# A change to a kernel

A Trainium2 kernel in raw Bass. Each change is traced through the code before it is run; then its result is given, and at the end why.

## The inputs

From the reference program:

~~~python
D_MODEL = 1024
BATCH = 1
SEQ = 256
DEPTH = 2
N_MIXERS = 2
N_ATTN_LAYERS = (DEPTH + 1) // 2
N_SSM_LAYERS = DEPTH // 2
HEAD_DIM = 64
N_HEADS = D_MODEL // (2 * HEAD_DIM)
Q_BLOCK = 128
REL_BUCKETS = 32
REL_MAX_DIST = 128
GROUP_CH = 16
GROUPS = D_MODEL // GROUP_CH
SSM_STATE = 64
SSM_CHUNK = 128
D_FF = 2816
FFN_RESIDUAL = 0.5
PLE_DIM = 256
N_NORMS = 8
RMS_EPS = 1e-6
NEG_INF = -1e30
DEPTH_2 = 1
N_Q_HEADS = 8
N_KV_HEADS = 2
WINDOW = 128
ATT_BLOCK = 128
N_BUCKETS = 32
MAX_DISTANCE = 128
REC_HEADS = 4
REC_KEY_DIM = 128
REC_VAL_DIM = 128
REC_CHUNK = 64
EPS = 1e-6
ATT_Q_W = N_Q_HEADS * HEAD_DIM
ATT_KV_W = N_KV_HEADS * HEAD_DIM
REC_K_W = REC_HEADS * REC_KEY_DIM
REC_V_W = REC_HEADS * REC_VAL_DIM
IN_W = ATT_Q_W + 2 * ATT_KV_W + 2 * REC_K_W + 2 * REC_V_W + 2 * D_MODEL
_drawn_inputs = setup_inputs
def setup_inputs(seed=0):
    out = dict(first_inputs(seed))
    for name, value in second_inputs(seed + 1).items():
        if name != "x":
            out[name + "_2"] = value
    return out
def setup_inputs(seed=0):
    import zlib
    import numpy as np
    out = dict(_drawn_inputs(seed))
    spreads = {}
    factors = {'ssm_lam_re': 64.0,
     'ssm_b_re': 2.856,
     'ssm_b_im': 2.865,
     'ssm_c_re': 2.846,
     'ssm_c_im': 2.875,
     'ssm_b_glu': 8.0,
     'rel_bias_2': 3.139,
     'norm_ffn1_2': 6.564,
     'norm_mix_2': 4.636,
     'attn_sinks_2': 64.0,
     'rec_norm_2': 34.198,
     'norm_ffn2_2': 6.859,
     'norm_ple_2': 64.0,
     'w_ple_gate_2': 2.921}
    for name, (base, spread) in spreads.items():
        noise = np.random.default_rng([zlib.crc32(name.encode()), seed]).standard_normal(out[name].shape)
        drawn = base * np.exp(spread * noise) if base else spread * noise
        out[name] = __import__('jax').numpy.asarray(drawn.astype(out[name].dtype))
    for name, factor in factors.items():
        out[name] = (out[name] * factor).astype(out[name].dtype)
    return out
~~~

## The kernel

This version passes the check below. Parts that the changes do not touch are left out, as marked.

~~~python
import math
from contextlib import ExitStack
import numpy as np
import concourse.bass as bass
from concourse import mybir
D = 1024
S = 256
FF = 2816
NF = FF // 128
U = 2048
HU = U // 2
# ... lines 12 to 18 stand in the diff
NG = 23
MAGIC = 12582912.0
TWO_PI = 6.2831850051879883
FFN_AT = (0, 98, 174, 256, 332, 452)
ATTN_AT, PLE_AT, GLU_AT, MIX_AT = 66, (164, 322, 518), 240, 398
N_HALF = 528
N_SET = 13
POST = (1, 2, 3, 4, 5, 6, 7, 8)
GATED = (4, 6, 8, 12)
PLACED, STORED = 5, 12
# ... lines 29 to 45 stand in the diff
    base = [0]
    for n in per:
# ... lines 48 to 50 left out
n_sq = counts([n + 2 for n in N_SQ1])
n_yg = counts(N_SQ1)
# ... lines 53 to 55 left out
n_gate = counts([2 * int(k in GATED) for k in range(N_SET)])
n_one = counts([1] * N_SET)
n_tr = counts([1 if k == PLACED else 0 if k == STORED else 2 for k in range(N_SET)])
n_ev = counts([0 if k in (PLACED, STORED) else 2 for k in range(N_SET)])
# ... lines 60 to 62 left out
    def wait_ge(self, s, n):
        if self.seen.get(id(s), 0) < n:
            self.seen[id(s)] = n
            self.e.wait_ge(s, n)
class Weave:
# ... lines 68 to 71 left out
    def fill(self, n=1):
        while n and self.tasks:
            t = self.tasks.pop(0)
            if next(t, t) is not t:
                self.tasks.append(t)
                n -= 1
# ... lines 78 to 87 left out
def program(nc, w, rows, cols, pT, b1c, ssm_s, ssm_b, ssm_c, ssm_cc, oh, idn, eo, x, out, scr):
    f32, f32r, i32 = mybir.dt.float32, mybir.dt.float32r, mybir.dt.int32
    ALU, ACT, AX = mybir.AluOpType, mybir.ActivationFunctionType, mybir.AxisListType
    MUL, ADD, SUB, MAX, BYP = ALU.mult, ALU.add, ALU.subtract, ALU.max, ALU.bypass
    ctx = ExitStack()
    with ctx:
        def sb(name, shape, dt=f32):
            return ctx.enter_context(nc.sbuf_tensor(name, shape, dt))
        def sem(name):
            return ctx.enter_context(nc.semaphore(name))
# ... lines 98 to 102 left out
        xhi = sb("xhi", [128, 8, S], f32r)
        xlo = sb("xlo", [128, 8, S], f32r)
        hhi = sb("hhi", [128, 4, S], f32r)
        hlo = sb("hlo", [128, 4, S], f32r)
        wk = sb("wk", [128, 4 * S])
# ... lines 108 to 113 left out
        idt = sb("idt", [128, 128])
# ... lines 115 to 120 left out
        PS = ctx.enter_context(nc.psum_tensor("PS", [128, 8, 512], f32))
# ... lines 122 to 135 left out
        def in128(a):
            return a.rearrange("p (b t) -> p b t", t=128)
# ... lines 138 to 144 left out
        s_raw = [sem(f"s_raw{i}") for i in range(NRAW)]
        s_row = [sem(f"s_row{i}") for i in range(2)]
        l_x = [sem(f"l_x{i}") for i in range(2)]
        l_id, l_b1, l_ct, l_snk, l_lam, l_eo = (sem("l_" + n) for n in ("id", "b1", "ct", "snk", "lam", "eo"))
        l_pr = sem("l_pr")
        l_tab = [sem(f"l_tab{k}") for k in range(2)]
        l_big = [sem(f"l_big{k}") for k in range(2)]
        s_scr = sem("s_scr")
        l_par = sem("l_par")
        l_bc = sem("l_bc")
        l_ca = sem("l_ca")
        l_gb = sem("l_gb")
# ... lines 157 to 162 stand in the diff
        s_phi, s_plo, s_gate, s_gated = (sem(n) for n in ("s_phi", "s_plo", "s_gate", "s_gated"))
        s_g8, s_vv, s_lam, s_lexp, s_qk = (sem(n) for n in ("s_g8", "s_vv", "s_lam", "s_lexp", "s_qk"))
        a_sc, a_add, a_max, a_exp, a_rc, a_at, a_pt, a_aT, a_av, a_sq, a_r, a_on, a_xt, a_oh, a_ol = (
            sem("a_" + n) for n in
            ("sc", "add", "max", "exp", "rc", "at", "pt", "aT", "av", "sq", "r", "on", "xt", "oh", "ol"))
        s_turn, s_aT, s_c0, s_k0, s_k5, s_wT, s_xr, m_gg, m_Sv, m_av2, m_sf = (
            sem(n) for n in ("s_turn", "s_aT", "s_c0", "s_k0", "s_k5", "s_wT", "s_xr", "m_gg", "m_Sv", "m_av2", "m_sf"))
        s_vc, s_gc, s_sin, s_zc, s_zk, s_sp, s_kp, s_kb, s_wt, s_wl, s_cst = (
            sem(n) for n in ("s_vc", "s_gc", "s_sin", "s_zc", "s_zk", "s_sp", "s_kp", "s_kb", "s_wt", "s_wl", "s_cst"))
        s_pt, s_u, s_uv, s_pw, s_z0, s_in, s_st, s_ys, s_gelu, s_ghi, s_glo, s_z1, s_z2, s_sig = (
            sem(n) for n in ("s_pt", "s_u", "s_uv", "s_pw", "s_z0", "s_in", "s_st", "s_ys", "s_gelu", "s_ghi", "s_glo",
                             "s_z1", "s_z2", "s_sig"))
        m_lb, m_lexp, m_aT, m_zero, m_f, m_q, m_aq, m_ak, m_av, m_ii, m_rg, m_sg = (
            sem(n) for n in ("m_lb", "m_lexp", "m_aT", "m_zero", "m_f", "m_q", "m_aq", "m_ak", "m_av", "m_ii", "m_rg", "m_sg"))
# ... lines 177 to 257 left out
        ii = cut(2 * 512).rearrange("p (h n) -> p h n", h=2)
# ... lines 259 to 282 left out
            return a.rearrange("p (g t) -> p g t", t=16)
        def half_(a, u):
# ... lines 285 to 300 stand in the diff
            def weights(v):
                while at[0] <= min((v - 1) // 2 + NRAW, N_HALF // 2 - 1):
                    u = at[0]
                    at[0] += 1
                    if u >= NRAW:
                        q.wait_ge(s_lo, 2 * (u - NRAW) + 2)
                    sp.dma_start(raw[:, u % NRAW, :], w[u]).then_inc(s_raw[u % NRAW], 16)
            def row(i):
                sp.dma_start(gr[:, i % 2, :], rows[i:i + 1, :].to_broadcast([128, D])).then_inc(s_row[i % 2], 16)
            def settle_rows(k):
                weights(LAST[BEFORE[k]] + 4 if k else 3)
                if k in ROW_G1:
                    q.wait_ge(s_yg, n_yg(k, 1))
# ... lines 314 to 317 left out
            def bias_in(k):
                if k:
                    q.wait_ge(s_X, n_x(8, 1))
# ... lines 321 to 327 stand in the diff
                for i, (a, o, n) in enumerate(((0, 0, 256), (256, 128, 128))):
                    src = bass.AP(tensor=scr.tensor, offset=scr.offset + k * 16 * 384 + o, ap=[[1, 128], [384, b_nh[k]], [1, n]])
                    sp.dma_start(big[k][:, :, a:a + n], src).then_inc(l_big[k], 16)
            def ple_in(layer):
                q.wait_ge(s_X, n_x((2, 6, 10)[layer], 1))
                sp.dma_start(pr_t, pT[layer]).then_inc(l_pr, 16)
            sp.dma_start(X[:, 0, :], x[0, 0:128, :]).then_inc(l_x[0], 16)
            row(0)
            sp.dma_start(idt[:, :], idn).then_inc(l_id, 16)
# ... lines 337 to 347 left out
            weights(LAST["v"])
            q.wait_ge(s_xn, n_two(1, 1))
# ... lines 350 to 364 stand in the diff
            weights(LAST["ffn2"] - 1)
            q.wait_ge(s_ys, 1)
# ... lines 367 to 388 left out
        def gpsimd(g):
# ... lines 390 to 400 left out
            def settle(k):
                for h in range(2):
                    if k in POST:
                        q.wait_ge(s_sq, n_sq(k, h, 1))
                        rstd(ms1[k][h], r1[k][h], ss1[k][h], 0, None, 1e-6 / W_OF[k] ** 2, s_r1)
                    q.wait_ge(s_sq, n_sq(k, h))
                    rstd(ms2[k][h], r2[k][h], ss2[k][h], 0, None, 1e-6, s_r2)
# ... lines 408 to 476 left out
        def scalar(a):
            q = Waits(a)
            bg, ahead = Weave(), Ahead()
            def split(v):
                for u in ahead.upto(v):
                    q.wait_ge(s_raw[u // 2 % NRAW], 16 * (u // 2 // NRAW + 1))
                    if u >= NSLOT:
                        q.wait_ge(s_used, u - NSLOT + 1)
                    a.activation(whi[:, u % NSLOT, :], raw[:, u // 2 % NRAW, u % 2 * HU:u % 2 * HU + HU], ACT.Copy).then_inc(s_hi, 1)
            def half_unit(v, n=1):
                split(v + AHEAD)
                bg.fill(n)
            def linear(name, kts, head=1, tail=1, there=None, n_fill=1):
                v0 = LAST[name] - kts + 1
                for ks in groups(kts, head, tail):
                    for k in ks:
                        split(v0 + k + (AHEAD if len(ks) == 1 else 0))
                        if there:
                            there(k)
                    bg.fill(n_fill)
# ... lines 497 to 518 left out
            def evict_hi(k, h):
                if k == STORED:
                    return
                if k == PLACED:
# ... lines 523 to 526 left out
                    for s in range(T):
                        for j in range(2):
                            a.activation(u[32 * s:32 * s + 32, :, j, :], p[32 * j:32 * j + 32, :, :, s], ACT.Copy).then_inc(s_u, 1)
                    return
                for kq in range(2):
                    q.wait_ge(s_tr, n_tr(k, h, kq))
                    p = PS[:, tr_bank(k, h, kq), :].rearrange("p (k t) -> p k t", k=4)
                    a.activation(xhi[:, 4 * kq:4 * kq + 4, 128 * h:128 * h + 128], p, ACT.Copy).then_inc(s_xhi, 1)
            def settle(k, h, mid=-1, end=-1):
                squares(k, h)
                squares2(k, h)
                split(mid)
                evict_hi(k, h)
                split(end)
            def sigmoid(k, h, z):
# ... lines 542 to 567 stand in the diff
                a.activation(phi[:, 0:2, :], pr_t, ACT.Copy).then_inc(s_phi, 1)
            def ple(layer):
                k = (3, 7, 11)[layer]
                v = PLE_AT[layer]
                settle(k, 0, v + 2, v + 3)
                settle(k, 1, v + 5, v + 9)
                for h in range(2):
                    y_ready(q, k + 1, h)
                    sigmoid(k + 1, h, flat(2 * h))
                    settle(k + 1, h, *((v + 10, v + 11), (v + 13, v + 15))[h])
            def heads(i, seen):
                b0, b1, bo = A_BANK[i]
                pr, at, aTi, sc = prs[i], ats[i], aTs[i], scs[i]
                for h in range(i, 8, 2):
                    n = h // 2
# ... lines 583 to 695 left out
            def s5():
                for m in range(2):
# ... lines 698 to 706 left out
                    a.activation(xhi[:, 4 * m:4 * m + 4, :], yg[:, 4 * m:4 * m + 4, :], ACT.Copy).then_inc(s_ghi, 1)
                linear("glu1", 8)
                linear("glu2", 8, tail=6)
                for h in range(2):
                    q.wait_ge(s_z2, h + 1)
                    sigmoid(6, h, xn[:, h, :])
                    v = FFN_AT[3]
                    settle(6, h, *((v, v + 1), (v + 3, v + 5))[h])
            def mixers():
                v0, done = [MIX_AT], set()
                def pair():
                    half_unit(v0[0])
                    half_unit(v0[0] + 1)
                    v0[0] += 2
                    return v0[0]
# ... lines 722 to 768 left out
                def sliding():
                    for j in range(4):
# ... lines 771 to 793 left out
                        q.wait_ge(a_av, 8 + j + 1)
                        a.activation(hhi[:, j, :], PS[:, 6, 0:S], ACT.Copy).then_inc(a_oh, 1)
# ... lines 796 to 801 stand in the diff
                for j in range(2):
                    q.wait_ge(s_used, pair())
                    a.activation(fq[:, 2 * j:2 * j + 2, :], two(4 + n % 2), ACT.Sigmoid).then_inc(m_sf, 1)
                    n += 1
                for j in range(2):
                    q.wait_ge(s_used, pair())
                    a.activation(qq[:, 2 * j:2 * j + 2, :], two(4 + n % 2), ACT.Copy)
                    a.activation(gg[:, 2 * j:2 * j + 2, :], two(4 + n % 2), ACT.Copy).then_inc(m_q, 1)
                    n += 1
                bg.add(recurrence())
                for j in range(2):
                    q.wait_ge(s_used, pair())
                    a.activation(turned(flat4(aq[:, 2 * j:2 * j + 2, :])), in128(PS[:, 4 + n % 2, :]), ACT.Copy).then_inc(m_aq, 1)
                    n += 1
                half_unit(v0[0])
                q.wait_ge(s_used, v0[0] + 1)
                a.activation(ak, PS[:, 4 + n % 2, 0:S], ACT.Copy).then_inc(m_ak, 1)
                n += 1
                half_unit(v0[0] + 1, 0)
                q.wait_ge(s_used, v0[0] + 2)
                a.activation(av, PS[:, 4 + n % 2, 0:S].rearrange("p (h n) -> p h n", h=2), ACT.Copy).then_inc(m_av, 1)
# ... lines 823 to 834 stand in the diff
                        bg.fill()
                    if j in (4, 6):
# ... lines 837 to 850 stand in the diff
                a.activation(xhi[:, 0:4, :], gg, ACT.Copy).then_inc(m_rhi, 1)
                for j in range(8):
                    split(v0[0] + AHEAD)
                    v0[0] += 1
                    if j < 6:
                        q.wait_ge(m_mg, j + 1)
                        a.activation(m_place[j][0], sgm[j][:, 0, :], ACT.Copy).then_inc(m_phi, 1)
                q.wait_ge(s_used, v0[0])
                for j in (6, 7):
                    q.wait_ge(m_mg, j + 1)
                    a.activation(m_place[j][0], sgm[j][:, 0, :], ACT.Copy).then_inc(m_phi, 1)
# ... lines 862 to 895 left out
        def vector(v):
# ... lines 897 to 899 left out
            def split(u0):
                for u in ahead.upto(u0):
                    q.wait_ge(s_hi, u + 1)
                    i = u % NSLOT
                    src = raw[:, u // 2 % NRAW, u % 2 * HU:u % 2 * HU + HU]
                    v.tensor_tensor(wlo[:, i, :], src, whi[:, i, :].bitcast(f32), SUB).then_inc(s_lo, 1)
            def half_unit(u, n=1):
                split(u + AHEAD)
                bg.fill(n)
            def linear(name, kts, head=1, tail=1, there=None, n_fill=1):
                v0 = LAST[name] - kts + 1
                for ks in groups(kts, head, tail):
                    for k in ks:
                        split(v0 + k + (AHEAD if len(ks) == 1 else 0))
                        if there:
                            there(k)
                    bg.fill(n_fill)
# ... lines 917 to 993 left out
            def evict_lo(k, h):
                if k in (PLACED, STORED):
                    return
                for kq in range(2):
                    q.wait_ge(s_xhi, n_ev(k, h, kq))
                    p = PS[:, tr_bank(k, h, kq), :].rearrange("p (k t) -> p k t", k=4)
                    f = (slice(None), slice(4 * kq, 4 * kq + 4), slice(128 * h, 128 * h + 128))
                    v.tensor_tensor(xlo[f], p, xhi[f].bitcast(f32), SUB).then_inc(s_xlo, 1)
            def settle(k, h, mid=-1, end=-1):
                times_g(k, h)
                add_x(k, h)
                norm(k, h)
                split(mid)
# ... lines 1007 to 1027 stand in the diff
                v.tensor_tensor(plo[:, 0:2, :], pr_t, phi[:, 0:2, :].bitcast(f32), SUB).then_inc(s_plo, 1)
            def ple(layer):
                k = (3, 7, 11)[layer]
                u = PLE_AT[layer]
                settle(k, 0, u + 2, u + 3)
                settle(k, 1, u + 5, u + 9)
                for h in range(2):
                    settle(k + 1, h, *((u + 10, u + 11), (u + 13, u + 15))[h])
            def bias_tiles(k):
                for _ in range(6):
                    yield
                nh = b_nh[k]
                q.wait_ge(s_bt, k + 1)
                v.tensor_copy(b_vec[0:nh, :], PS[0:nh, 7, 0:384]).then_inc(s_vec, 1)
# ... lines 1042 to 1045 left out
            def heads(i, seen):
                b0, _, bo = A_BANK[i]
                sc, pr, at = scs[i], prs[i], ats[i]
                for h in range(i, 8, 2):
# ... lines 1050 to 1096 left out
                    hi, lo = o_place[h]
# ... lines 1098 to 1243 left out
            def s5():
# ... lines 1245 to 1282 left out
                for h in range(2):
                    if h:
                        q.wait_ge(s_used, LAST["glu1"] + 1)
                    else:
                        q.wait_ge(s_y, LINEARS.index("glu1") + 1)
# ... lines 1288 to 1290 left out
                for h in range(2):
                    if h:
                        q.wait_ge(s_used, LAST["glu2"] + 1)
                    else:
                        q.wait_ge(s_y, LINEARS.index("glu2") + 1)
                    v.tensor_tensor(xn[:, h, :], flat(2 * h), gb, ADD).then_inc(s_z2, 1)
                    u = FFN_AT[3]
                    settle(6, h, *((u, u + 1), (u + 3, u + 5))[h])
            def mixers():
                v0, done = [MIX_AT], set()
                def pair():
                    half_unit(v0[0])
                    half_unit(v0[0] + 1)
                    v0[0] += 2
# ... lines 1305 to 1410 left out
                def sliding():
                    for j in range(4):
# ... lines 1413 to 1443 left out
                        q.wait_ge(a_oh, 8 + j + 1)
                        v.tensor_tensor(hlo[:, j, :], PS[:, 6, 0:S], hhi[:, j, :].bitcast(f32), SUB).then_inc(a_ol, 1)
# ... lines 1446 to 1451 stand in the diff
                q.wait_ge(m_lb, 1)
                v.tensor_tensor(lb[:, 4:8], p0, lb[:, 0:4], SUB).then_inc(m_lb, 1)
                v.tensor_tensor(lb[:, 8:12], p1, lb[:, 0:4], SUB).then_inc(m_lb, 1)
# ... lines 1455 to 1476 left out
                pair()
                half_unit(v0[0])
# ... lines 1479 to 1496 stand in the diff
                v.tensor_tensor(xlo[:, 0:4, :], gg, xhi[:, 0:4, :].bitcast(f32), SUB).then_inc(m_rlo, 1)
                for j in range(8):
                    split(v0[0] + AHEAD)
                    v0[0] += 1
                    q.wait_ge(s_used, v0[0])
# ... lines 1502 to 1505 left out
                    if j < 6:
                        q.wait_ge(m_phi, j + 1)
                        v.tensor_tensor(m_place[j][1], sgm[j][:, 0, :], m_place[j][0].bitcast(f32), SUB).then_inc(m_plo, 1)
# ... lines 1509 to 1549 left out
        def tensor(pe):
            q = Waits(pe)
            bg = Weave()
            def mm(o, l, r, start, stop):
                return pe.matmul(o, l, r, start=start, stop=stop)
            def mm_add(o, l, r):
                return pe.matmul(o, l, r, start=False, stop=True, skip_group_check=True)
            def weight(u):
                q.wait_ge(s_lo, u + 1)
                return whi[:, u % NSLOT, :], wlo[:, u % NSLOT, :]
            def run(parts, base, last, by_half=None, between={}, order=None):
                for h, n in order or [(h, n) for h in range(2) for n in range(len(parts))]:
                    if by_half is not None and n == 0:
                        q.wait_ge(s_xlo, n_ev(by_half, h))
                    if (h, n) in between:
                        between[h, n]()
                    u, ahi, alo, first, end = parts[n]
                    hi, lo = weight(u)
                    l_hi, l_lo = ahi[:, 128 * h:128 * h + 128], alo[:, 128 * h:128 * h + 128]
                    for i, (l, r) in enumerate(((l_hi, hi), (l_hi, lo), (l_lo, hi))):
                        for c in range(2):
                            e = mm(PS[:, base + 2 * h + c, :], l, r[:, 512 * c:512 * c + 512], first and i == 0, end and i == 2)
                    if h:
                        e.then_inc(s_used, 1)
                    elif last and n == len(parts) - 1:
                        e.then_inc(s_y, 1)
            def linear(name, acts, base=0, head=1, tail=1, by_half=None, between={}, ready=None, n_fill=1, order=None):
                kts = len(acts)
                v0 = LAST[name] - kts + 1
                for ks in [list(range(kts))] if order else groups(kts, head, tail):
                    at = dict(between) if len(ks) > 1 else {}
                    parts = []
                    for n, k in enumerate(ks):
                        if len(ks) == 1:
                            weight(v0 + k)
                        parts.append((v0 + k, *acts[k], k == 0, k == kts - 1))
                        if ready:
                            at[0, n] = lambda k=k: ready(k)
                    run(parts, base, ks[-1] == kts - 1, by_half if ks[0] == 0 else None, at, order)
                    bg.fill(n_fill)
            def halves(*spans):
                return [(h, n) for h, a, b in spans for n in range(a, b)]
            def half_unit(u, o):
                hi, lo = (a.rearrange("p (k n) -> p k n", k=8) for a in weight(u))
                for k in range(8):
                    mm(o, hi[:, k, :], xhi[:, k, :], k == 0, False)
# ... lines 1596 to 1611 stand in the diff
                if k == STORED:
                    return
                q.wait_ge(l_id, 16)
                if k == PLACED:
                    q.wait_ge(s_wl, 16)
                    q.wait_ge(s_xn, n_two(k, h))
                    b = (4, 6)[h]
                    for i in range(8):
                        e = pe.transpose(PS[:, b + i // 4, 128 * (i % 4):128 * (i % 4) + 128], xn[:, h, 128 * i:128 * i + 128], idt[:, :])
                    e.then_inc(s_tr, 1)
                    return
                if k in (1, 9):
                    q.wait_ge(s_vec, (2, 5)[k // 9])
                for kq in range(2):
                    q.wait_ge(s_xn, n_two(k, h, kq))
                    for i in range(4):
                        e = pe.transpose(PS[:, tr_bank(k, h, kq), 128 * i:128 * i + 128],
                                         xn[:, h, 128 * (4 * kq + i):128 * (4 * kq + i) + 128], idt[:, :])
# ... lines 1630 to 1674 stand in the diff
                at = {(0, 3): lambda: transposed(k, 1)}
                if layer < 2:
                    at[1, 7] = lambda: transposed(k + 1, 0)
                linear(f"gate{layer}", x_acts, 0, by_half=k, between=at, order=halves((0, 0, 4), (1, 0, 2), (0, 4, 8), (1, 2, 8)))
            def bias_tiles(k):
                for _ in range(6):
                    yield
                q.wait_ge(s_xlo, n_ev((0, 8)[k], 1))
                q.wait_ge(l_tab[k], 32)
                mm(PS[0:b_nh[k], 7, 0:384], b_tab[0:32, 0:b_nh[k]], b_oh[0:32, :], True, True).then_inc(s_bt, 1)
# ... lines 1685 to 1731 left out
            def attention():
                transposed(1, 0)
                linear("v", x_acts, 0, by_half=1, between={(0, 4): lambda: transposed(1, 1)},
                       order=halves((0, 0, 6), (1, 0, 2), (0, 6, 8), (1, 2, 8)))
# ... lines 1736 to 1788 left out
            def s5():
# ... lines 1790 to 1814 left out
                linear("glu1", x_acts, 4, ready=lambda k: q.wait_ge(s_glo, k // 4 + 1))
                q.wait_ge(s_gelu, 2)
                linear("glu2", x_acts, 0, tail=6, between={(1, 5): lambda: transposed(6, 0)})
            def mixers():
                u0, done, nb = [MIX_AT], set(), [0]
# ... lines 1820 to 1825 left out
                        q.wait_ge(s, c)
                def pair():
# ... lines 1828 to 1837 stand in the diff
                def recurrence():
                    for i in range(7):
# ... lines 1840 to 1923 left out
                def sliding():
                    for j in range(4):
# ... lines 1926 to 1949 left out
                        for i in range(2):
                            vl = [av[:, c, 64 * i:64 * i + 64] for c in range(2)]
                            o = PS[64 * i:64 * i + 64, 6, :]
                            mm(o[:, 128:256], vl[0], w_TT[:, i, 0:128], True, False)
                            mm(o[:, 128:256], vl[1], w_TT[:, i, 128:256], False, True)
                            e = mm(o[:, 0:128], vl[0], w_TT[:, i, 256:384], True, True)
                        e.then_inc(a_av, 1)
# ... lines 1957 to 1967 stand in the diff
                q.wait_ge(m_f, 8)
                q.wait_ge(m_zero, 1)
                mm(PS[:, 3, 0:S], zero.to_broadcast([128, 128]), fq[:, 0, :], True, True)
# ... lines 1971 to 1978 left out
                hi, lo = weight(u0[0] + 1)
                for h in range(2):
                    o = PS[:, 4 + nb[0] % 2, 128 * h:128 * h + 128]
                    for k in range(8):
                        f = slice(128 * k, 128 * k + 128)
                        l_hi, l_lo = (z[:, k, 128 * h:128 * h + 128] for z in (xhi, xlo))
                        mm(o, l_hi, hi[:, f], k == 0, False)
                        mm(o, l_hi, lo[:, f], False, False)
                        e = mm(o, l_lo, hi[:, f], False, k == 7)
                e.then_inc(s_used, 1)
# ... lines 1989 to 2016 stand in the diff
                    hi, lo = (z.rearrange("p (m k n) -> p m k n", m=2, k=4) for z in weight(u0[0]))
                    u0[0] += 1
# ... lines 2019 to 2061 left out
def pack(i):
    units = []
    def ws(*tiles):
        units.append(np.concatenate([t.reshape(8, 128, 128).transpose(1, 0, 2).reshape(128, HU) for t in tiles], 1))
    def rows_(m, n=1024):
        per = U // n
        k = m.reshape(-1, per, 128, n)
        for j in range(k.shape[0]):
# ... lines 2070 to 2080 stand in the diff
        if l == 0:
            qkv = i["attn_w_qkv"][0]
            rows_(qkv[:, 2 * D:])
# ... lines 2084 to 2090 left out
        rows_(i["ple_w_proj"][l])
        rows_(i["ple_w_gate"][l])
    ffn(i["w_ffn1_in_2"][0], i["w_ffn1_out_2"][0])
# ... lines 2094 to 2099 stand in the diff
    head = lambda h: aq[:, 64 * h:64 * h + 64]
# ... lines 2101 to 2107 stand in the diff
        ws(cut(ga, j), cut(gb, j))
    wa = i["w_att_proj_2"][0].reshape(8, 64, D)
    wa = np.concatenate([wa[h] for n in range(4) for h in (n, n + 4)], 0)
    pairs = [np.concatenate([cut(wa, j), cut(i["w_rec_proj_2"][0], j)], 0) for j in range(8)]
# ... lines 2112 to 2179 left out
~~~

## The check

Each version is built for the chip and then run in the instruction-level simulator with its race detector on. The run must end, and the outputs must be finite and agree with the reference within bounds. A version can fail by a data race, a semaphore race, a deadlock, NaN or inf, wrong values, a read of memory that it has not written, or a refusal by the build. The simulator fills memory that was never written with NaN and refuses most reads of bytes that still belong to an earlier tile.

## Change 1, to the kernel above

~~~diff
--- before.py
+++ after.py
@@ -12,7 +12,8 @@
 NRAW = 2
 NSLOT = 6
 AHEAD = 3
-EARLY = 3
+NA = 4
+NW = NF - NA
 TAIL = 4
 NCH = 64
 T = 4
@@ -29,17 +30,21 @@
 ROW_G1 = {1: 1, 2: 3, 3: 5, 4: 7, 5: 9, 6: 13, 7: 15, 8: 17}
 ROW_G2 = (0, 2, 4, 6, 8, 10, 14, 16, 18, 19, 20, 21, 22)
 ROW_GLU = (11, 12)
-LINEARS = ("ffn0", "v", "wo", "ffn1", "proj0", "gate0", "ffn2", "glu1", "glu2", "ffn3", "proj1", "gate1", "ffn4",
-           "w_out", "ffn5", "proj2", "gate2")
+LINEARS = ("first0", "ffn0", "v", "wo", "first1", "ffn1", "proj0", "gate0", "first2", "ffn2", "glu1", "glu2", "first3", "ffn3",
+           "proj1", "gate1", "first4", "ffn4", "ri", "w_out", "first5", "ffn5", "proj2", "gate2")
 BEFORE = ("", "ffn0", "wo", "ffn1", "gate0", "ffn2", "glu2", "ffn3", "gate1", "ffn4", "w_out", "ffn5", "gate2")
 LO, HI = slice(0, 512), slice(512, D)
 def up_at(n, f):
-    return FFN_AT[n] + (2 * f if f < 2 else 4 + 6 * (f // 2 - 1) + 2 * (f % 2))
+    return FFN_AT[n] + (8, 12)[f - NA] if f < NA + 2 else FFN_AT[n] + 16 + 6 * (f // 2 - 3) + 2 * (f % 2)
 def down_at(n, f):
-    j = f // 2
-    return FFN_AT[n] + (8 + 6 * j if j < NF // 2 - 1 else 64) + f % 2
+    if f < NA:
+        return FFN_AT[n] + 10 + 4 * (f // 2) + f % 2
+    return FFN_AT[n] + (20 + 6 * (f // 2 - 2) if f < NF - 2 else 64) + f % 2
+def nth(n, f):
+    return NW * n + f - NA
 LAST = {f"ffn{n}": down_at(n, NF - 1) for n in range(6)}
-LAST.update(v=ATTN_AT + 7, wo=ATTN_AT + 31, glu1=GLU_AT + 7, glu2=GLU_AT + 15, w_out=MIX_AT + 53)
+LAST.update(ri=MIX_AT + 3, v=ATTN_AT + 7, wo=ATTN_AT + 31, glu1=GLU_AT + 7, glu2=GLU_AT + 15, w_out=MIX_AT + 53)
+LAST.update({f"first{n}": FFN_AT[n] + 7 for n in range(6)})
 LAST.update({f"proj{i}": PLE_AT[i] + 1 for i in range(3)})
 LAST.update({f"gate{i}": PLE_AT[i] + 9 for i in range(3)})
 def counts(per):
@@ -157,6 +162,7 @@
         s_out = sem("s_out")
         s_hi, s_lo, s_used, s_y = (sem(n) for n in ("s_hi", "s_lo", "s_used", "s_y"))
         s_silu, s_hm, s_hhi, s_hlo = (sem(n) for n in ("s_silu", "s_hm", "s_hhi", "s_hlo"))
+        e_silu, e_hm, e_tr, e_hhi, e_hlo = (sem(n) for n in ("e_silu", "e_hm", "e_tr", "e_hhi", "e_hlo"))
         s_sq, s_yg, s_ms, s_r1, s_X, s_r2, s_xn = (sem(n) for n in ("s_sq", "s_yg", "s_ms", "s_r1", "s_X", "s_r2", "s_xn"))
         s_tr, s_xhi, s_xlo, s_mh = (sem(n) for n in ("s_tr", "s_xhi", "s_xlo", "s_mh"))
         s_bt, s_vec = sem("s_bt"), sem("s_vec")
@@ -285,16 +291,13 @@
             return a.rearrange("p (g u t) -> p g u t", u=2, t=16)[:, :, u, :]
         m_place = [(xhi[:, 4 + j, :], xlo[:, 4 + j, :]) for j in range(4)] + [(phi[:, j, :], plo[:, j, :]) for j in range(2)]
         m_place += [(xhi[:, j, :], xlo[:, j, :]) for j in range(2)]
-        M_PAIR = MIX_AT + 38
-        M_OUT = MIX_AT + 46
-        def m_half(j):
-            return MIX_AT + 18 + 2 * (j + (j > 4) + (j > 6) + (j == 4) + (j == 6))
-        def y_ready(q, k, h):
-            name = BEFORE[k]
+        def half_ready(q, name, h):
             if h:
                 q.wait_ge(s_used, LAST[name] + 1)
             else:
                 q.wait_ge(s_y, LINEARS.index(name) + 1)
+        def y_ready(q, k, h):
+            half_ready(q, BEFORE[k], h)
         def sync(sp):
             q = Waits(sp)
             at = [0]
@@ -321,7 +324,7 @@
                 sp.dma_start(b_tab[0:32, 0:b_nh[k]], b_src[k]).then_inc(l_tab[k], 16)
                 sp.dma_start(b_oh[0:32, :], oh).then_inc(l_tab[k], 16)
             def bias_out(k):
-                weights(up_at(4 * k, 5) + 1)
+                weights(FFN_AT[4 * k] + 15)
                 q.wait_ge(s_vec, (2, 5)[k])
                 sp.dma_start(scr[k, 0:b_nh[k], :], b_vec[0:b_nh[k], :]).then_inc(s_scr, 16)
                 q.wait_ge(s_scr, 16 * k + 16)
@@ -350,15 +353,15 @@
             sp.dma_start(lv, ssm_s[2].to_broadcast([128, 256])).then_inc(l_lam, 16)
             settle_rows(2)
             ple_in(0)
-            weights(up_at(1, 0))
+            weights(FFN_AT[1] + 9)
             for i, d in enumerate((z_lre, z_lim, z_ldt, dsk)):
                 sp.dma_start(d, ssm_s[1][i]).then_inc(l_par, 16)
             settle_rows(3)
             settle_rows(4)
-            weights(up_at(2, 0))
+            weights(FFN_AT[2])
             for i, d in enumerate(s_b):
                 sp.dma_start(d, ssm_b[i]).then_inc(l_bc, 16)
-            weights(up_at(2, 2))
+            weights(FFN_AT[2] + 6)
             q.wait_ge(s_tr, n_tr(4, 1))
             for i, d in enumerate(c0):
                 sp.dma_start(d, ssm_c[i]).then_inc(l_bc, 16)
@@ -542,26 +545,45 @@
                 for f in (LO, HI):
                     a.activation(xn[:, h, f], z[:, f], ACT.Sigmoid).then_inc(s_gate, 1)
             def ffn(n):
+                v0 = FFN_AT[n]
+                split(v0 + 7)
+                for h in range(2):
+                    half_ready(q, f"first{n}", h)
+                    if h:
+                        q.wait_ge(e_hm, 2 * n + 1)
+                    else:
+                        q.wait_ge(s_sq, n_sq((0, 2, 4, 6, 8, 10)[n], 1))
+                    a.activation(wk[:, LO], PS[:, 4 + 2 * h, :], ACT.Silu).then_inc(e_silu, 1)
+                    split(v0 + (9, 13)[h])
+                    q.wait_ge(e_tr, 2 * n + h + 1)
+                    a.activation(hhi[:, 0:4, 128 * h:128 * h + 128], in128(PS[:, 4 + 2 * h, :]), ACT.Copy).then_inc(e_hhi, 1)
+                    if h == 0:
+                        split(v0 + 11)
                 def up(f):
-                    F = NF * n + f
                     half_unit(up_at(n, f))
                     half_unit(up_at(n, f) + 1)
-                    if f == 0:
-                        q.wait_ge(s_sq, n_sq((0, 2, 4, 6, 8, 10)[n], 1))
                     q.wait_ge(s_used, up_at(n, f) + 2)
-                    if f >= 2:
-                        q.wait_ge(s_hm, F - 1)
+                    if f >= NA + 2:
+                        q.wait_ge(s_hm, nth(n, f) - 1)
+                    else:
+                        q.wait_ge(e_hm, 2 * n + 2)
                     b = 4 + f % 3
                     a.activation(sg[:, f % 2, :], PS[:, b, 0:S], ACT.Silu).then_inc(s_silu, 1)
-                    q.wait_ge(s_hm, F + 1)
-                    if f >= 4:
-                        q.wait_ge(s_used, down_at(n, f - 4) + 1)
+                    q.wait_ge(s_hm, nth(n, f) + 1)
+                    q.wait_ge(s_used, down_at(n, f - 4) + 1)
                     a.activation(hhi[:, f % 4, :], hf[:, f % 2, :], ACT.Copy).then_inc(s_hhi, 1)
-                for j in range(NF // 2):
+                def down(f):
+                    half_unit(down_at(n, f), 2)
+                for f in range(NA, NA + 2):
+                    up(f)
+                    down(2 * (f - NA))
+                    down(2 * (f - NA) + 1)
+                for j in range(3, NF // 2):
                     up(2 * j)
                     up(2 * j + 1)
-                    for f in (2 * j - 2, 2 * j - 1) if 0 < j <= (NF - TAIL) // 2 else ():
-                        half_unit(down_at(n, f), 2)
+                    if 2 * j < NF - TAIL + 2:
+                        down(2 * j - 2)
+                        down(2 * j - 1)
                 split(down_at(n, NF - 1) + NSLOT - TAIL)
             def ple_start(layer):
                 q.wait_ge(l_pr, 16 * layer + 16)
@@ -796,6 +818,11 @@
                         yield
                 settle(9, 0, MIX_AT + 2, MIX_AT + 3)
                 settle(9, 1, MIX_AT + 4, MIX_AT + 5)
+                for h in range(2):
+                    half_ready(q, "ri", h)
+                    a.activation(ii[:, h, :], PS[:, h, :], ACT.Copy).then_inc(m_ii, 1)
+                    split(MIX_AT + 6 + h)
+                v0[0] += 4
                 q.wait_ge(m_lb, 3)
                 a.activation(lb[:, 4:12], lb[:, 4:12], ACT.Exp).then_inc(m_lexp, 1)
                 n = 0
@@ -823,12 +850,6 @@
                 n += 1
                 v0[0] += 2
                 bg.add(sliding())
-                for c in range(4):
-                    half_unit(v0[0], 2)
-                    v0[0] += 1
-                q.wait_ge(s_used, v0[0])
-                for h in range(2):
-                    a.activation(ii[:, h, :], PS[:, h, :], ACT.Copy).then_inc(m_ii, 1)
                 bg.add(later())
                 for j in range(8):
                     while j < 2 and "d" not in done:
@@ -837,14 +858,14 @@
                         q.wait_ge(s_used, pair())
                         a.activation(sgr[:, j - 4:j - 2, :], two(4 + n % 2), ACT.Sigmoid).then_inc(m_rg, 1)
                         n += 1
-                        bg.fill(4)
+                        bg.fill(5)
                     q.wait_ge(s_used, pair())
                     if j == 0:
                         q.wait_ge(l_big[1], 32)
                         q.wait_ge(m_fs, 10)
                     a.activation(sgm[j], two(4 + n % 2), ACT.Sigmoid).then_inc(m_sg, 1)
                     n += 1
-                    bg.fill(4)
+                    bg.fill(5)
                 done.add("rg")
                 bg.drain()
                 q.wait_ge(m_rec, 2)
@@ -1007,21 +1028,42 @@
                 evict_lo(k, h)
                 split(end)
             def ffn(n):
+                u0 = FFN_AT[n]
+                split(u0 + 7)
+                for h in range(2):
+                    q.wait_ge(e_silu, 2 * n + h + 1)
+                    if h:
+                        q.wait_ge(e_tr, 2 * n + 1)
+                    v.tensor_tensor(wk[:, HI], PS[:, 5 + 2 * h, :], wk[:, LO], MUL).then_inc(e_hm, 1)
+                    split(u0 + (9, 13)[h])
+                    q.wait_ge(e_hhi, 2 * n + h + 1)
+                    t = slice(128 * h, 128 * h + 128)
+                    v.tensor_tensor(hlo[:, 0:4, t], in128(PS[:, 4 + 2 * h, :]), hhi[:, 0:4, t].bitcast(f32), SUB).then_inc(e_hlo, 1)
+                    if h == 0:
+                        split(u0 + 11)
                 def up(f):
-                    F = NF * n + f
                     half_unit(up_at(n, f))
                     half_unit(up_at(n, f) + 1)
-                    q.wait_ge(s_silu, F + 1)
-                    if f >= 2:
-                        q.wait_ge(s_hlo, F - 1)
+                    q.wait_ge(s_silu, nth(n, f) + 1)
+                    if f >= NA + 2:
+                        q.wait_ge(s_hlo, nth(n, f) - 1)
+                    else:
+                        q.wait_ge(e_tr, 2 * n + 2)
                     v.tensor_tensor(hf[:, f % 2, :], PS[:, 4 + f % 3, S:2 * S], sg[:, f % 2, :], MUL).then_inc(s_hm, 1)
-                    q.wait_ge(s_hhi, F + 1)
+                    q.wait_ge(s_hhi, nth(n, f) + 1)
                     v.tensor_tensor(hlo[:, f % 4, :], hf[:, f % 2, :], hhi[:, f % 4, :].bitcast(f32), SUB).then_inc(s_hlo, 1)
-                for j in range(NF // 2):
+                def down(f):
+                    half_unit(down_at(n, f), 2)
+                for f in range(NA, NA + 2):
+                    up(f)
+                    down(2 * (f - NA))
+                    down(2 * (f - NA) + 1)
+                for j in range(3, NF // 2):
                     up(2 * j)
                     up(2 * j + 1)
-                    for f in (2 * j - 2, 2 * j - 1) if 0 < j <= (NF - TAIL) // 2 else ():
-                        half_unit(down_at(n, f), 2)
+                    if 2 * j < NF - TAIL + 2:
+                        down(2 * j - 2)
+                        down(2 * j - 1)
                 split(down_at(n, NF - 1) + NSLOT - TAIL)
             def ple_start(layer):
                 q.wait_ge(s_phi, layer + 1)
@@ -1446,6 +1488,8 @@
                         yield
                 settle(9, 0, MIX_AT + 2, MIX_AT + 3)
                 settle(9, 1, MIX_AT + 4, MIX_AT + 5)
+                split(MIX_AT + 7)
+                v0[0] += 4
                 p0, p1 = ct[:, 0:4], ct[:, 4:8]
                 q.wait_ge(l_ct, 16)
                 v.tensor_tensor(lb[:, 0:4], p0, p1, MAX).then_inc(m_lb, 1)
@@ -1479,18 +1523,15 @@
                 half_unit(v0[0] + 1, 0)
                 v0[0] += 2
                 bg.add(sliding())
-                for c in range(4):
-                    half_unit(v0[0], 2)
-                    v0[0] += 1
                 bg.add(later())
                 for j in range(8):
                     while j < 2 and "d" not in done:
                         bg.fill()
                     if j in (4, 6):
                         pair()
-                        bg.fill(4)
+                        bg.fill(5)
                     pair()
-                    bg.fill(4)
+                    bg.fill(5)
                 done.add("rg")
                 bg.drain()
                 q.wait_ge(m_rhi, 1)
@@ -1596,16 +1637,6 @@
                     mm(o, hi[:, k, :], xlo[:, k, :], False, False)
                     e = mm(o, lo[:, k, :], xhi[:, k, :], False, k == 7)
                 e.then_inc(s_used, 1)
-            def unit_of_half(u, b, c, h):
-                hi, lo = (a.rearrange("p (k n) -> p k n", k=8) for a in weight(u))
-                t = slice(128 * h, 128 * h + 128)
-                o = PS[:, b, c + 128 * h:c + 128 * h + 128]
-                for k in range(8):
-                    mm(o, hi[:, k, :], xhi[:, k, t], k == 0, False)
-                    mm(o, hi[:, k, :], xlo[:, k, t], False, False)
-                    e = mm(o, lo[:, k, :], xhi[:, k, t], False, k == 7)
-                if h:
-                    e.then_inc(s_used, 1)
             x_acts = [(xhi[:, k, :], xlo[:, k, :]) for k in range(8)]
             p_acts = [(phi[:, k, :], plo[:, k, :]) for k in range(2)]
             def transposed(k, h):
@@ -1630,45 +1661,57 @@
                     e.then_inc(s_tr, 1)
             def ffn(n, first=True):
                 k = (0, 2, 4, 6, 8, 10)[n]
-                def up(f):
+                def turned_half(h):
+                    b = 4 + 2 * h
+                    q.wait_ge(e_hm, 2 * n + h + 1)
+                    for i in range(4):
+                        e = pe.transpose(PS[:, b, 128 * i:128 * i + 128], wk[:, 512 + 128 * i:640 + 128 * i], idt[:, :])
+                    e.then_inc(e_tr, 1)
+                def up(f, between=None):
                     b = 4 + f % 3
-                    if f >= 3:
-                        q.wait_ge(s_hm, NF * n + f - 2)
+                    if f >= NA + 3:
+                        q.wait_ge(s_hm, nth(n, f) - 2)
                     for i in range(2):
-                        if f < EARLY:
-                            unit_of_half(up_at(n, f) + i, b, S * i, 1)
-                        else:
-                            half_unit(up_at(n, f) + i, PS[:, b, S * i:S * i + S])
+                        half_unit(up_at(n, f) + i, PS[:, b, S * i:S * i + S])
+                        if between and i == 0:
+                            between()
                         bg.fill()
                 def part(f):
-                    q.wait_ge(s_hlo, NF * n + f + 1)
+                    if f < NA:
+                        q.wait_ge(e_hlo, 2 * n + 2)
+                    else:
+                        q.wait_ge(s_hlo, nth(n, f) + 1)
                     return down_at(n, f), hhi[:, f % 4, :], hlo[:, f % 4, :], f == 0, f == NF - 1
+                def down(f):
+                    weight(down_at(n, f))
+                    run([part(f)], 0, False)
+                    bg.fill(2)
+                def other_half():
+                    transposed(k, 1)
+                    if k in GATED:
+                        q.wait_ge(s_gated, n_gate(k, 1))
+                    if k == 2:
+                        q.wait_ge(s_yg, n_yg(k, 1))
+                        q.wait_ge(s_sq, n_sq(k, 1, 1))
                 if first:
                     transposed(k, 0)
-                q.wait_ge(s_xlo, n_ev(k, 0))
-                for f in range(EARLY):
-                    if f == 2:
-                        transposed(k, 1)
-                        if k in GATED:
-                            q.wait_ge(s_gated, n_gate(k, 1))
-                        if k == 2:
-                            q.wait_ge(s_yg, n_yg(k, 1))
-                            q.wait_ge(s_sq, n_sq(k, 1, 1))
-                    for i in range(2):
-                        unit_of_half(up_at(n, f) + i, 4 + f % 3, S * i, 0)
-                q.wait_ge(s_xlo, n_ev(k, 1))
-                for j in range(NF // 2):
+                linear(f"first{n}", x_acts, 4, by_half=k, between={(0, 5 if k else 2): other_half, (1, 6): lambda: turned_half(0)},
+                       order=halves((0, 0, 6), (1, 0, 2), (0, 6, 8), (1, 2, 8)), n_fill=0)
+                for f in range(NA, NA + 2):
+                    up(f, (lambda: turned_half(1)) if f == NA else None)
+                    down(2 * (f - NA))
+                    down(2 * (f - NA) + 1)
+                for j in range(3, NF // 2):
                     up(2 * j)
                     up(2 * j + 1)
-                    for f in (2 * j - 2, 2 * j - 1) if 0 < j <= (NF - TAIL) // 2 else ():
-                        weight(down_at(n, f))
-                        run([part(f)], 0, False)
-                        bg.fill(2)
+                    if 2 * j < NF - TAIL + 2:
+                        down(2 * j - 2)
+                        down(2 * j - 1)
                 run([part(f) for f in range(NF - TAIL, NF)], 0, True)
             def ple(layer):
                 k = (3, 7, 11)[layer]
                 q.wait_ge(s_plo, layer + 1)
-                q.wait_ge(s_hm, NF * (1, 3, 5)[layer] + NF)
+                q.wait_ge(s_hm, nth((1, 3, 5)[layer], NF))
                 v0 = PLE_AT[layer]
                 parts = [(v0 + i, *p_acts[i], i == 0, i == 1) for i in range(2)]
                 run(parts, 4, True, None, {(1, 0): lambda: transposed(k, 0)})
@@ -1828,10 +1871,7 @@
                     b = 4 + nb[0] % 2
                     bank_free(nb[0])
                     for i in range(2):
-                        if nb[0] < 2:
-                            unit_of_half(u0[0] + i, b, S * i, 1)
-                        else:
-                            half_unit(u0[0] + i, PS[:, b, S * i:S * i + S])
+                        half_unit(u0[0] + i, PS[:, b, S * i:S * i + S])
                         bg.fill()
                     nb[0] += 1
                     u0[0] += 2
@@ -1957,11 +1997,23 @@
                         yield
                         yield
                 transposed(9, 0)
-                q.wait_ge(s_xlo, n_ev(9, 0))
-                for i in range(4):
-                    unit_of_half(u0[0] + i, 4 + i // 2, S * (i % 2), 0)
-                transposed(9, 1)
-                q.wait_ge(s_xlo, n_ev(9, 1))
+                for h in range(2):
+                    q.wait_ge(s_xlo, n_ev(9, h))
+                    for c in range(4):
+                        hi, lo = weight(u0[0] + c)
+                        for k in range(2):
+                            kt = 2 * c + k
+                            f = slice(512 * k, 512 * k + 512)
+                            l_hi, l_lo = (z[:, kt, 128 * h:128 * h + 128] for z in (xhi, xlo))
+                            mm(PS[:, h, :], l_hi, hi[:, f], kt == 0, False)
+                            mm(PS[:, h, :], l_hi, lo[:, f], False, False)
+                            e = mm(PS[:, h, :], l_lo, hi[:, f], False, kt == 7)
+                        if h:
+                            e.then_inc(s_used, 1)
+                    if h == 0:
+                        e.then_inc(s_y, 1)
+                        transposed(9, 1)
+                u0[0] += 4
                 for _ in range(4):
                     pair()
                 q.wait_ge(l_eo, 16)
@@ -1989,28 +2041,15 @@
                 nb[0] += 1
                 u0[0] += 2
                 bg.add(sliding())
-                for c in range(4):
-                    hi, lo = weight(u0[0])
-                    u0[0] += 1
-                    for k in range(2):
-                        kt = 2 * c + k
-                        f = slice(512 * k, 512 * k + 512)
-                        for h in range(2):
-                            l_hi, l_lo = (z[:, kt, 128 * h:128 * h + 128] for z in (xhi, xlo))
-                            mm(PS[:, h, :], l_hi, hi[:, f], kt == 0, False)
-                            mm(PS[:, h, :], l_hi, lo[:, f], False, False)
-                            e = mm(PS[:, h, :], l_lo, hi[:, f], False, kt == 7)
-                    e.then_inc(s_used, 1)
-                    bg.fill(2)
                 bg.add(later())
                 for j in range(8):
                     while j < 2 and "d" not in done:
                         bg.fill()
                     if j in (4, 6):
                         pair()
-                        bg.fill(4)
+                        bg.fill(5)
                     pair()
-                    bg.fill(4)
+                    bg.fill(5)
                 done.add("rg")
                 bg.drain()
                 for j in range(8):
@@ -2070,11 +2109,16 @@
             units.append(k[j].transpose(1, 0, 2).reshape(128, U))
     def ffn(w_in, w_out):
         down = w_out.reshape(NF // 2, 256, D)
-        for j in range(NF // 2):
-            for f in (2 * j, 2 * j + 1):
-                ws(w_in[:, 128 * f:128 * f + 128], w_in[:, FF + 128 * f:FF + 128 * f + 128])
-            if j:
-                rows_(down[j - 1])
+        def up(f):
+            ws(w_in[:, 128 * f:128 * f + 128], w_in[:, FF + 128 * f:FF + 128 * f + 128])
+        rows_(np.concatenate([w_in[:, 0:128 * NA], w_in[:, FF:FF + 128 * NA]], 1))
+        for j in range(2):
+            up(NA + j)
+            rows_(down[j])
+        for j in range(3, NF // 2):
+            up(2 * j)
+            up(2 * j + 1)
+            rows_(down[j - 1])
         rows_(down[NF // 2 - 1])
     for l in range(2):
         ffn(i["ffn_w_in"][l, 0], i["ffn_w_out"][l, 0])
@@ -2094,6 +2138,7 @@
     w = i["w_in_2"][0]
     aq, ak, av, rq, rf, ri, rg, ga, gb = np.split(w, np.cumsum([512, 128, 128, 512, 512, 512, 512, 1024]), axis=1)
     cut = lambda m, j: m[:, 128 * j:128 * j + 128]
+    rows_(ri, 512)
     for m in (rf, rq):
         for j in range(2):
             ws(cut(m, 2 * j), cut(m, 2 * j + 1))
@@ -2101,7 +2146,6 @@
     for j in range(2):
         ws(*(np.concatenate([head(n), head(n + 4)], 1) for n in (2 * j, 2 * j + 1)))
     ws(ak, av)
-    rows_(ri, 512)
     for j in range(8):
         if j in (4, 6):
             ws(cut(rg, j - 4), cut(rg, j - 3))
~~~

### Trace

1. The hunks in order.
   - Constants: EARLY goes; NA=4 and NW=18 arrive.
   - LINEARS gains first0..first5 and ri, which moves s_y thresholds. up_at and down_at are renumbered, which moves s_used thresholds; nth is new, and LAST gains first0..first5 and ri.
   - New semaphores e_silu, e_hm, e_tr, e_hhi and e_hlo. half_ready is split out of y_ready.
   - sync: the bias_out, l_par and l_bc thresholds move.
   - scalar ffn: silu into wk LO, hhi from banks 4 and 6. Mixer: ii is evicted early.
   - vector ffn: product into wk HI, hlo from banks 4 and 6. Mixer: split and v0 move, and fill(4) becomes fill(5).
   - tensor: unit_of_half goes. linear("first") writes banks 4..7, turned_half transposes wk HI, and ri goes to banks 0 and 1.
   - pack: the FFN order changes, and ri moves to the front of the mixer.

2. Packing against indices. `rows_` of a 1024x1024 matrix gives 4 units, which are halves 0..7. Then up 4 is 8,9; down 0,1 is 10,11; up 5 is 12,13; down 2,3 is 14,15. At j=3, up 6 is 16,17, up 7 is 18,19, and down 4,5 is 20,21. At j=10, up 20 is 16+42=58 and up 21 is 60; then 62,63 and 64,65 follow. down_at(18)=20+6*7=62 and down_at(20)=64. The total is 66 halves, equal to 164-98 for FFN 1. The loop bound `2 * j < NF - TAIL + 2` is 2j<20, so j=3..9 consumes down 4..17 and the tail run takes 18..21. The layout agrees.

3. s_y counts. `run` increments s_y once per linear at (0,7). The LINEARS order matches program order: first, ffn, then the rest, with ri between ffn4 and w_out, where its h=0 pass increments s_y by hand. ri also raises s_used four times in its h=1 pass. Both counts stay consistent.

4. Do wk and the banks race inside the new block? The second silu waits `e_hm, 2 * n + 1`, so LO has been read. The second product waits `e_tr, 2 * n + 1`, so HI has been transposed. The first silu waits n_sq(k,1). turned_half(0) overwrites bank 4 only after e_hm, which follows e_silu, the reader of bank 4. up(4) writes bank 5, whose reader was the first product, already waited for. up(5) writes bank 6 after down(0) waited `e_hlo, 2 * n + 2`. up(7) returns to bank 5 and waits nth(7)-2=1, which is the product of up(4). PE transposes SBUF into PSUM and only ScalarE and VectorE read PSUM, so the operands are legal. These orderings hold.

5. Does the ring stall after the first linear? Scalar's `split(v0 + 7)` needs s_used for unit 1, raised at (1,1), before turned_half. `split(v0 + 13)` needs s_used at 13-6+1=8, which is the whole first linear. up(4) on scalar waits s_used for down 0 (half 10), while its own half_units have already split to 9+3=12. PE's down(0) needs e_hlo and half 10, both available. There is no cycle here.

6. bias_tiles and bank 7: `n_fill=0` keeps background work out of the first linear. In up(4), between() waits e_hm 2n+2, the reader of bank 7, before the first bg.fill. That wait closes it.

7. Does PE reach the second-half transpose before scalar and vector block on it? The new call is `between={(0, 5 if k else 2): other_half, ...}` with order (0,0)..(0,5), (1,0).... In `run` the between function is called at the head of iteration (0,5). Iterations (0,0)..(0,4) have by then each executed `hi, lo = weight(u)`, so halves 0..4 of the FFN must be split: `q.wait_ge(s_lo, u + 1)` with u=FFN_AT+4. The removed code called transposed(k,1) at f==2, after up 0 and up 1, which took only halves 0..3.

8. Who splits half 4? Take FFN 2, k=4, after ple(0), v=PLE_AT[0]=164 and FFN_AT[2]=174. Scalar runs `settle(k + 1, h, *((v + 10, v + 11), (v + 13, v + 15))[h])`. For h=0 that splits to 174, then 175 after the eviction. For h=1 it splits mid = 177, then runs `evict_hi(k, h)`, and only afterwards `split(end)` = 179. So before evict_hi(4,1), halves to 177 = FFN_AT[2]+3 are prepared. Half 178 is not.

9. Is upto inclusive? The Ahead class is left out. `linear` with a multi-tile group calls split(v0 + k) with no margin and PE uses tile k, and the end of ffn, down_at+NSLOT-TAIL=67, fills exactly six slots, 62..67, when inclusive. Inclusive is the reading under which those lines work, and an exclusive one would be worse. squares and squares2 are unseen too, but take only (k, h); the printed split points are mid and end.

10. Follow the cycle for k=4. Scalar in evict_hi(4,1) waits `s_tr, n_tr(k, h, kq)`. That increment comes from transposed(4,1). Its only printed issue point is other_half in ffn(2), since ple's `at[1, 7]` issues transposed(k + 1, 0), half 0 only. PE has stopped before it at (0,4), in weight(178), waiting s_lo at 179. Vector raises that in split after s_hi 179, which scalar raises only in split(179), behind evict_hi. Vector itself stops in evict_lo(4,1), waiting s_xhi from the same eviction. Scalar waits for PE, and PE waits for scalar.

11. Could another route supply half 178? The raw ring and slots are not the limit: slot reuse of 178 needs s_used 173, the gate's unit 172, which PE finishes without help. Background tasks run only in fill, which settle does not call. ScalarE and VectorE queues are strict FIFO, as the Trainium skill states for PSUM's engines, so the later split cannot overtake the waiting eviction. Nothing breaks the cycle.

12. The same pattern elsewhere. FFN 3 after s5 has `(v + 3, v + 5)` for settle(6, 1), with the same shortage of one half. FFN 4 through ple(1) repeats it. FFN 0 uses position 2 and needs halves 0,1 only. FFN 1 and FFN 5 depend on settle calls in omitted lines. By contrast the gate linear needs offsets 2..4 at (0,3) and its mid is v+5, which has room.

13. Remaining places. ri: PE needs 4 halves before transposed(9,1), and scalar's mid is MIX_AT+4, enough. Before ri, banks 0 and 1 hold ffn4's first-half y and then the output of transposed(9,0); the wait on n_ev(9,0) orders both as consumed. The ii buffer's earlier owner stands in omitted lines. The mixer's j=4,6 fills change equally on all three engines.

14. Weighing: bank and wk ordering in the new block close, and so does the packing. The move of the second-half transpose from after four halves to after five, with settle's mid left at v+3, makes a certain circular wait by FFN 2 on every schedule. The forecast is a deadlock.

Verdict before the run: it deadlocks (chance of passing: 10 in 100).

### Result

The version deadlocked.

~~~text
DeadlockException: Deadlock detected!
simulate(): machine quiescent with 49 timeline(s) still parked — deadlock:
  core 0 I-10122: parked on SemWait { wait: SyncWait { sync_type: semaphore, id: 124, ant_name: Some("s_lo"), wait_mode: sem_ge_imm, wait_value: Some(179), wait_reg: None }, receive_overhead_ns: 29 }
  core 0 I-1812: parked on SemWait { wait: SyncWait { sync_type: semaphore, id: 143, ant_name: Some("s_tr"), wait_mode: sem_ge_imm, wait_value: Some(19), wait_reg: None }, receive_overhead_ns: 8 }
~~~

## Trying a fix

Step 10 found this. `s_lo` at 179 is half 178, FFN 2's fifth; `s_tr` at 19 is `n_tr(4, 1, 0)`. The transpose must precede the fifth tile, as `settle`'s mid guarantees only four halves. Moving the call from 5 to 4 mends every later FFN in one line.

~~~diff
--- before.py
+++ after.py
@@ -1696,5 +1696,5 @@
                 if first:
                     transposed(k, 0)
-                linear(f"first{n}", x_acts, 4, by_half=k, between={(0, 5 if k else 2): other_half, (1, 6): lambda: turned_half(0)},
+                linear(f"first{n}", x_acts, 4, by_half=k, between={(0, 4 if k else 2): other_half, (1, 6): lambda: turned_half(0)},
                        order=halves((0, 0, 6), (1, 0, 2), (0, 6, 8), (1, 2, 8)), n_fill=0)
                 for f in range(NA, NA + 2):
~~~

PE now needs halves 174 to 177 before `transposed(4, 1)`, exactly those that `split(mid)` supplies; 178 and 179 follow the eviction through `split(end)`. FFN 3 and 4 have the same margin, and the old kernel also asked for four halves. Banks 6 and 7 are still written only after `n_ev(k, 1)`. The risk lies in what the deadlock hid: the ssm_c loads, the early ri evictions and buffer overlaps in left-out lines. Chance of passing: 77 in 100.

The patched version passed the check.

The run confirms that four halves are enough before the second-half transpose. It was a simulator run, not one on a chip. The patch cures the fault and keeps the change; it gives up one tile of matmuls ahead of that transpose. Raising `settle`'s mids by one half on both engines should also do, but that was not run. "Mends every later FFN" is too wide. FFN 1 needed no mending, as the failing run got past it with the call at 5. For FFN 5 the settle call is left out, so whether it needed mending is not shown, though the whole patched run ended.

## Why change 1 failed

The rule that decides the case is in the code: a half is split before TensorE reads it, so no read before a transpose may need a half split after the wait for that transpose. Before the change `transposed(k, 1)` ran at `f == 2`, after halves 0 to 3, which mid 177 covered. A chip would hang too: the waits form the cycle, and the Trainium skill gives ScalarE and VectorE strict FIFO queues.

The trace in hindsight. The forecast was right, by the right cause. Steps 7, 8 and 10 decided it, and the pass of the patched version bears them out.

Step 3 is false in one place: "once per linear at (0,7)". `run` increments s_y at `n == len(parts) - 1`, so proj does so at (0, 1) and the FFN tail at (0, 3). The once-per-linear count stands.

Step 9 rested on the left-out `Ahead`. The result supports inclusive `upto`, as TensorE stopped at half 178, not 177. Step 13 left the earlier owner of ii to omitted lines; the patched version ran through the mixer and passed.

Step 12's further places, FFN 3 and FFN 4, were not reached in the failing version. The patched version moves the call there as well, and no run tested them alone.

To carry over. When a transpose moves later inside a linear that reads a ring of prepared weights, count the halves the matmul engine consumes before it, and compare that with the last half the other engines prepare before they wait for that transpose.
